# A change to a kernel

A Trainium2 kernel in raw Bass. Each change is traced through the code before it is run; then its result is given, and at the end why.

## The inputs

From the reference program:

~~~python
D_MODEL = 1024
BATCH = 1
SEQ = 256
DEPTH = 1
HEAD_DIM = 64
DIL_GROUPS = ((128, 1), (512, 4), (2048, 16))
A_HEADS_PER_GROUP = 4
A_HEADS = A_HEADS_PER_GROUP * len(DIL_GROUPS)
A_OUT = A_HEADS_PER_GROUP * HEAD_DIM
B_HEADS = 4
B_V_DIM = 2 * HEAD_DIM
B_OUT = B_HEADS * B_V_DIM
C_HEADS = 4
C_OUT = C_HEADS * HEAD_DIM
IDX_HEADS = 8
IDX_DIM = 64
TOPK_MAX = 256
D_FF = 2816
NUM_BUCKETS = 32
MAX_DISTANCE = 2048
BIAS_HEADS = A_HEADS + B_HEADS + C_HEADS
Q_BLOCK = 128
RMS_EPS = 1e-6
A_QKV_COLS = 3 * A_HEADS * HEAD_DIM
B_QK_COLS = 4 * B_HEADS * HEAD_DIM
B_V_COLS = B_HEADS * B_V_DIM
C_COLS = C_HEADS * HEAD_DIM + 2 * HEAD_DIM
IDX_COLS = IDX_HEADS * IDX_DIM + IDX_DIM + IDX_HEADS
GATE_COLS = 3 * D_MODEL
N_IN = A_QKV_COLS + B_QK_COLS + B_V_COLS + C_COLS + IDX_COLS + GATE_COLS
CTX_LEN = 256
GRID_W = 64
HY_WIDTH = 512
HY_BANDS = 16
HY_EMB = 2 * HY_BANDS + 1
HY_FILTER_ORDER = 64
HY_DECAY_TARGET = 1e-2
HY_DECAY_SHORT = 0.3
HY_DECAY_LONG = 1.5
def setup_inputs(seed=0):
    out = dict(first_inputs(seed))
    for name, value in second_inputs(seed + 1).items():
        if name != "x":
            out[name + "_2"] = value
    return out
def setup_inputs(seed=0):
    import zlib
    import numpy as np
    out = dict(_drawn_inputs(seed))
    spreads = {}
    factors = {'diff_lambda': 3.464,
     'hy_conv_b_2': 3.187,
     'hy_ffn_b1_2': 4.201,
     'hy_ffn_b2_2': 2.736,
     'hy_freq_2': 7.518,
     'rw_ln_b_2': 7.163}
    for name, (base, spread) in spreads.items():
        noise = np.random.default_rng([zlib.crc32(name.encode()), seed]).standard_normal(out[name].shape)
        drawn = base * np.exp(spread * noise) if base else spread * noise
        out[name] = jnp.asarray(drawn.astype(out[name].dtype))
    for name, factor in factors.items():
        out[name] = (out[name] * factor).astype(out[name].dtype)
    return out
~~~

## The kernel

This version passes the check below. Parts that the changes do not touch are left out, as marked.

~~~python
import math
from contextlib import ExitStack
import concourse.bass as bass
import numpy as np
from concourse import mybir
P = 128
T = 256
TT = T // P
D = 1024
KC = D // P
D_FF = 2816
FC = D_FF // P
HD = 64
N_IN = 7880
A_COL, BQK_COL, BV_COL, C_COL, IX_COL, GATE_COL = 0, 2304, 3328, 3840, 4224, 4808
A_HEADS, B_HEADS, C_HEADS, IDX_HEADS = 12, 4, 4, 8
# ... lines 17 to 39 left out
class Stream:
    def __init__(self):
        self.src, self.first = [], {}
    def mark(self, name):
        self.first[name] = len(self.src)
# ... lines 45 to 51 left out
    def rows(self, name, w):
# ... lines 53 to 112 left out
def split_hi(nc, g, act, i):
# ... lines 114 to 117 left out
    nc.scalar.copy(g.whi[:, s % H, 0:n], g.ring[:, i % R, 0:n]).then_inc(g.hi_done, 1)
# ... lines 119 to 141 left out
    xn, ss, ps = g.xn, g.ss, g.ps
# ... lines 143 to 179 left out
class Normed:
    def __init__(self, nc, g, S, src, xn, j):
        self.nc, self.g, self.S, self.src, self.xn, self.j = nc, g, S, src, xn, j
# ... lines 183 to 219 left out
    def act_hi(self, act, q):
        act.wait_ge(self.S["n_scaled"], q + 1)
        self.nc.scalar.copy(self.place(0, q), self.g.xquarter[:]).then_inc(self.S["n_hi"], 1)
# ... lines 223 to 229 left out
        self.nc, self.g, self.S, self.src, self.gain, self.pair, self.first = nc, g, S, src, gain, pair, first
# ... lines 231 to 244 left out
        nc, g, S = self.nc, self.g, self.S
# ... lines 246 to 258 left out
        nc, g, S = self.nc, self.g, self.S
# ... lines 260 to 271 left out
def setup_phase(nc, g, I):
    with ExitStack() as ctx:
        S = Sems(nc, ctx, "setup")
        rows = ctx.enter_context(nc.sbuf_tensor("vec_rows", [P, 2, P], F32))
# ... lines 276 to 282 left out
        def _(act):
            def put(dst, src):
                act.dma_start(dst, src).then_inc(S["rows"], 16)
# ... lines 286 to 289 left out
            for names, counts, start, half in ((VEC_A, VEC_A_ROWS, ROW_A, 0), (VEC_B, VEC_B_ROWS, ROW_B, 1)):
                for n, k in zip(names, counts):
                    r0 = start[n]
                    if n == "qk_gain":
                        flat = I[n].rearrange("l a b e -> (l a b) e")
# ... lines 295 to 299 left out
                    flat = I[n].rearrange(f"{' '.join(letters)} -> ({' '.join(letters)})")
# ... lines 301 to 318 left out
        def _(pe):
            pe.wait_ge(S["rows"], n_rows[0])
            nc.tensor.transpose(g.ps[:, 0, 0:NA], rows[0:NA, 0, :], g.ident[0:NA, 0:NA])
            nc.tensor.transpose(g.ps[:, 1, 0:NB], rows[0:NB, 1, :], g.ident[0:NB, 0:NB]).then_inc(S["cols"], 1)
# ... lines 323 to 343 left out
def ffn_phase(nc, g, name, gain_row, beside=None):
    with ExitStack() as ctx:
        S = Sems(nc, ctx, name)
# ... lines 347 to 352 left out
        xt, ps = g.xt2, g.ps
        first = g.stream.first[name]
# ... lines 355 to 379 left out
        def _(pe):
            entry.pe(pe)
            for k in range(2 * pairs):
# ... lines 383 to 386 left out
                bank = ps[:, 2 * (m % 2) + u, :]
# ... lines 388 to 453 left out
        def _(dve):
# ... lines 455 to 462 left out
            def evacuate(k):
# ... lines 464 to 470 left out
                wait_used(g, dve, first + k)
# ... lines 472 to 490 left out
QT_CHUNKS = ([(A_COL + P * i, "qk_gain", 0 if i < 6 else 1) for i in range(12)]
# ... lines 492 to 495 left out
def mixer_phase(nc, g):
    with ExitStack() as ctx:
        S = Sems(nc, ctx, "mix")
        def sb(name, shape):
            return ctx.enter_context(nc.sbuf_tensor(name, shape, F32))
        pr = sb("proj", [P, TT, N_IN])
        ps = g.ps
        in0 = g.stream.first["w_in"]
        n_in = g.stream.first["w_branch_a"] - in0
        with ExitStack() as inner:
# ... lines 506 to 520 left out
            def copy_out(k):
                c0 = 256 * k
# ... lines 523 to 525 left out
            def _(act):
                entry.act(act)
                act.wait_ge(S1["rstd"], 1)
                def copy(k):
                    wait_used(g, act, in0 + k)
                    dst, src = copy_out(k)
                    for t in range(TT):
                        ins = nc.scalar.activation(dst[:, t], src[:, t], ACT.Copy, scale=g.ss[:, 6 + t:7 + t])
                    ins.then_inc(S1["copied"], 1)
# ... lines 535 to 542 left out
def mixer_attention(nc, g, pr):
    with ExitStack() as ctx:
        S = Sems(nc, ctx, "att")
        def sb(name, shape):
            return ctx.enter_context(nc.sbuf_tensor(name, shape, F32))
        ps = g.ps
        qt = sb("qt", [P, len(QT_CHUNKS), T])
        hs = sb("head_sums", [P, TT, 48])
        with ExitStack() as inner:
# ... lines 552 to 567 left out
            def _(act):
                for n, (t, c0, heads, h0) in enumerate(parts):
                    if n >= 2:
                        act.wait_ge(S1["summed"], n - 1)
                    nc.scalar.activation(sq[:, n % 2, 0:heads * HD], pr[:, t, c0:c0 + heads * HD], ACT.Square).then_inc(S1["squared"], 1)
                def evacuate(q):
# ... lines 574 to 580 left out
                    else:
                        nc.scalar.copy(qt[:, i, :], src).then_inc(S1["evac"], 1)
# ... lines 583 to 589 left out
            def scaled(n):
                t, c0, heads, h0 = parts[n]
# ... lines 592 to 599 left out
            def _(dve):
                for t in range(TT):
                    c0 = IX_COL + 512
                    nc.vector.tensor_copy(twice[:, t, 1, :].rearrange("p (a e) -> p a e", a=2),
                                          pr[:, t, c0:c0 + HD].unsqueeze(1).to_broadcast([P, 2, HD])).then_inc(S1["twice"], 1)
# ... lines 605 to 615 left out
                for n in range(BIAS_HEADS // 2):
                    dve.wait_ge(S1["flip_ps"], n + 1)
                    nc.vector.tensor_copy(bias_pairs[:, n], ps[:, 4 + n % 4, :]).then_inc(S1["flipped"], 1)
                    if n == 3:
                        dve.wait_ge(S1["unit0"], 3)
                        dve.wait_ge(S1["unit1"], 3)
                        for t in range(TT):
                            c0 = C_COL + 256
                            nc.vector.tensor_copy(twice[:, t, 0, :].rearrange("p (a e) -> p a e", a=2),
                                                  pr[:, t, c0:c0 + HD].unsqueeze(1).to_broadcast([P, 2, HD])).then_inc(S1["twice"], 1)
                dve.wait_ge(S1["flipped"], BIAS_HEADS // 2)
            @block.tensor
            def _(pe):
# ... lines 629 to 634 left out
                for q, i in enumerate(order):
                    c0 = QT_CHUNKS[i][0]
# ... lines 637 to 641 left out
                    if single:
                        pe.wait_ge(S1["twice"], TT if c0 > C_COL + 256 else 2 * TT)
# ... lines 644 to 660 left out
def index_scores(nc, g, pr, qt, score):
    with ExitStack() as ctx:
        S = Sems(nc, ctx, "idx")
        def sb(name, shape):
            return ctx.enter_context(nc.sbuf_tensor(name, shape, F32))
        relu = sb("relu", [P, 2, 2, T])
        wix = sb("wix", [P, TT, IDX_HEADS])
        ps = g.ps
# ... lines 669 to 671 left out
        def _(pe):
            for i, (t, m) in enumerate(pairs):
# ... lines 674 to 680 left out
                mm.then_inc(S["raw"], 1)
        @block.scalar
        def _(act):
            for i, (t, m) in enumerate(pairs):
                nk = causal_keys(t)[0]
                act.wait_ge(S["raw"], i + 1)
# ... lines 687 to 691 left out
        def _(dve):
            ch = Chain(dve, S["dve"])
            c0 = IX_COL + IDX_HEADS * HD + HD
# ... lines 695 to 729 left out
def softmax_units(nc, g, pr, qt, score, keep):
    with ExitStack() as ctx:
        S = Sems(nc, ctx, "sm")
        def sb(name, shape):
            return ctx.enter_context(nc.sbuf_tensor(name, shape, F32))
# ... lines 735 to 738 left out
        ps, o = g.ps, g.o
# ... lines 740 to 764 left out
        def _(pe):
# ... lines 766 to 790 left out
            def outputs(i):
# ... lines 792 to 795 left out
                for j in range(n_turn[u]):
                    for kt in range(t + 1):
# ... lines 798 to 802 left out
                        first = n == 0 if joint else kt == 0
# ... lines 804 to 815 left out
        def _(act):
            def copy_turned(i):
# ... lines 818 to 823 left out
                nc.scalar.copy(pt[:, i % 2, 0:n, :], src).then_inc(S["pt"], 1)
# ... lines 825 to 925 left out
def column_product(nc, g, pe, i, bank, entry=None):
# ... lines 927 to 942 left out
def turn_rows(nc, g, pe, S, src, dst_name, n, bank0=0):
# ... lines 944 to 957 left out
def turned_hi(nc, g, act, S, pair, dst_name, n, bank0=0):
    for q in range(TT * n // 4):
        act.wait_ge(S[dst_name + "_turned"], q + 1)
        nc.scalar.copy(*turned_place(g, pair[0], q, n, bank0)).then_inc(S[dst_name + "_hi"], 1)
def turned_lo(nc, g, dve, S, pair, dst_name, n, bank0=0):
# ... lines 963 to 967 left out
def mixer_out(nc, g, pr):
    with ExitStack() as ctx:
        S = Sems(nc, ctx, "mo")
        def sb(name, shape):
            return ctx.enter_context(nc.sbuf_tensor(name, shape, F32))
        ps, o = g.ps, g.o
# ... lines 974 to 997 left out
        def _(act):
            def hi_o(q):
# ... lines 1000 to 1003 left out
                else:
                    nc.scalar.copy(dst, from_).then_inc(S["ot_hi"], 1)
# ... lines 1006 to 1009 left out
            def hi_y(q):
                act.wait_ge(S["yt_turned"], q + 1)
                nc.scalar.copy(*turned_y(0, q)).then_inc(S["yt_hi"], 1)
# ... lines 1013 to 1041 left out
        def _(dve):
# ... lines 1043 to 1072 left out
            for t in range(TT):
                o3 = o[:, t, 256:768].rearrange("p (h e) -> p h e", e=P)
                v.tensor_tensor(o3, o3, st[:, t, 0:4].unsqueeze(2).to_broadcast([P, 4, P]), ALU.mult).then_inc(S["b_normed"], 1)
# ... lines 1076 to 1152 left out
def token_product(nc, g, pe, lhs, i0, n_tiles, k0=0):
# ... lines 1154 to 1162 left out
def allocate(nc, ctx, g):
    def sb(name, shape):
        return ctx.enter_context(nc.sbuf_tensor(name, shape, F32))
    g.ps = ctx.enter_context(nc.psum_tensor("ps", [P, 8, 512], F32))
# ... lines 1167 to 1173 left out
    g.hi_done, g.tiles_split, g.split_used = (
        ctx.enter_context(nc.semaphore(n)) for n in ("hi_done", "tiles_split", "split_used"))
# ... lines 1176 to 1190 left out
def first_block(nc, g, I, ctx, dump=None):
    with ExitStack() as mine:
        def sb(name, shape):
            return mine.enter_context(nc.sbuf_tensor(name, shape, F32))
# ... lines 1195 to 1224 left out
CH = 32
# ... lines 1226 to 1239 left out
    for k, (c0, c1) in enumerate(IN2_PARTS):
# ... lines 1241 to 1249 left out
class Modulation:
    steps = {k: 2 if k in (2, 5, 8, 11, 14) else 1 for k in range(2, 21)}
    TAPS, NORM, LAST, SPEC = 6, 12, 13, 14
    def __init__(self, nc, g, I, S, ctx, name):
        def sb(nm, shape, scope=ctx):
            return scope.enter_context(nc.sbuf_tensor(f"{name}_{nm}", shape, F32))
        self.nc, self.g, self.I, self.S, self.ps = nc, g, I, S, g.ps
# ... lines 1257 to 1262 left out
        self.csil, self.rows, self.sel = sb("csil", [P, KC, 32]), sb("mod_rows", [P, 2, 256]), sb("mod_sel", [P, 2])
# ... lines 1264 to 1275 left out
        I, S = self.I, self.S
# ... lines 1277 to 1298 left out
        S = self.S
# ... lines 1300 to 1303 left out
        S, ps, mm_, fz = self.S, self.ps, self.nc.tensor.matmul, self.fz
# ... lines 1305 to 1391 left out
    def act_end(self, act):
        act.wait_ge(self.S["post_turned"], 1)
        self.nc.scalar.copy(self.post_rows[:], self.ps[0:2 * KC, 3, 0:P]).then_inc(self.S["post_rows"], 1)
    def act_start(self, act):
        S, nc, g = self.S, self.nc, self.g
# ... lines 1397 to 1399 left out
    def act(self, act, k):
        S, nc = self.S, self.nc
        for i in self.of.get(k, ()):
# ... lines 1403 to 1405 left out
            nc.scalar.copy(self.rows[:, i % 2, :], self.ps[:, 4 + i % 2, 0:256]).then_inc(S["mod_rows"], 1)
# ... lines 1407 to 1421 left out
        S, tt = self.S, self.nc.gpsimd.tensor_tensor
# ... lines 1423 to 1431 left out
        S, g, ps, v, arg, k2 = self.S, self.g, self.ps, self.nc.vector, self.arg, self.k2
# ... lines 1433 to 1465 left out
    def dve_end(self, dve, ch):
        S, g, v = self.S, self.g, self.nc.vector
        dve.wait_ge(S["mod_turned"], self.n_tiles)
        m3 = g.mod[:].rearrange("p (m r) -> p m r", r=2)
        v.tensor_tensor(m3, self.ps[:, 6, 0:96].rearrange("p (m r) -> p m r", r=2),
                        col(g, "mod_b_2", 0, 48).unsqueeze(2).to_broadcast([P, 48, 2]), ALU.add).then_inc(S["mod_read"], 1)
# ... lines 1472 to 1481 left out
def feature_product(g, nc, pe, S, i0, n_chunks, x, banks=4, after={}):
# ... lines 1483 to 1502 left out
def mix_neighbours(v, ch, dst, src, own, prev, nxt, add=None):
# ... lines 1504 to 1514 left out
    def __init__(self, nc, g, I, S, sb, keys, banks, squares=None):
        self.nc, self.g, self.I, self.S, self.keys, self.banks = nc, g, I, S, keys, banks
# ... lines 1517 to 1557 left out
def context_phase(nc, g, I, z):
    with ExitStack() as ctx:
        S = Sems(nc, ctx, "ctx")
        def sb(name, shape):
            return ctx.enter_context(nc.sbuf_tensor(name, shape, F32))
        raw = sb("ctx_raw", [P, 9, T])
# ... lines 1564 to 1584 left out
        def _(act):
# ... lines 1586 to 1588 left out
            def copy_out(k):
                for n in range(2 * k, min(2 * k + 2, 9)):
                    wait_feature(g, act, S, i0, n, 8)
                    nc.scalar.copy(raw[:, n, :], g.ps[:, n % 4, 0:T]).then_inc(S["fcopied"], 1)
# ... lines 1593 to 1625 left out
def project_phase(nc, g, I, z, zh, yh):
    with ExitStack() as ctx:
        S = Sems(nc, ctx, "proj2")
        def sb(name, shape):
            return ctx.enter_context(nc.sbuf_tensor("pj_" + name, shape, F32))
        raw = sb("raw", [P, 4, T])
# ... lines 1632 to 1635 left out
        ps, hs = g.ps, g.hs
# ... lines 1637 to 1692 left out
        def _(act):
            def copy_out(k):
                for n in (2 * k, 2 * k + 1):
# ... lines 1696 to 1698 left out
                    nc.scalar.copy(raw[:, n % 4, :], ps[:, n % banks, 0:T]).then_inc(S["fcopied"], 1)
                if k == 5:
                    act.wait_ge(S["zturn"], 1)
                    for t in range(TT):
                        nc.scalar.copy(zt[:, t], ps[:, 4 + t, :]).then_inc(S["zt"], 1)
# ... lines 1704 to 1711 left out
        def _(dve):
            ch = Chain(dve, S["dve"])
            v = nc.vector
            def mix(n):
                dve.wait_ge(S["fcopied"], n + 1)
                f = features[n]
                if f < HYC:
                    ins = mix_neighbours(v, ch, zh[:, f, :], raw[:, n % 4, :], col(g, "hy_conv_w_2", HYC + f),
                                         col(g, "hy_conv_w_2", f), col(g, "hy_conv_w_2", 2 * HYC + f), col(g, "hy_conv_b_2", f))
                else:
                    c = f - HYC
                    ins = mix_neighbours(v, ch, z[:, c, :], raw[:, n % 4, :], g.own[:, c:c + 1],
                                         col(g, "rw_mu_2", c), col(g, "rw_mu_2", RWC + c))
                ins.then_inc(S["mixed"], 1)
            def multiply(h):
                cols = slice(T * h, T * h + T)
# ... lines 1728 to 1762 left out
def recurrence_phase(nc, g, I, z, store, ctx_only, name):
    with ExitStack() as ctx:
        def sb(n, shape):
            return ctx.enter_context(nc.sbuf_tensor(f"{name}_{n}", shape, F32))
# ... lines 1767 to 1770 left out
        if not ctx_only:
            part |= {"g1": sb("g1", [P, PAIRS, T]), "g2": sb("g2", [P, TT, RW_HEADS, P])}
        st = sb("state", [P, NCH, PAIRS, HD])
        for d in range(2):
            recurrence_inputs(nc, g, I, z, ar, bk, tok, pc, store, part, st, ctx_only, f"{name}{d}", d)
            recurrence_chunks(nc, g, ar, bk, tok, pc, store, part, ctx_only, f"{name}{d}", d)
        recurrence_states(nc, g, store, part, st, ctx_only, f"{name}1", 1)
def recurrence_inputs(nc, g, I, z, ar, bk, tok, pc, store, part, st, ctx_only, name, d):
    with ExitStack() as ctx:
        S = Sems(nc, ctx, name + "i")
        def sb(nm, shape):
            return ctx.enter_context(nc.sbuf_tensor(f"{name}i_{nm}", shape, F32))
# ... lines 1783 to 1786 left out
        ps, kk = g.ps, g.kk
        turn0 = 2 if d else 6
        before = States(nc, g, S, store, part, st, ctx_only, 0) if d else None
# ... lines 1790 to 1793 left out
        def chunked(x):
            return x.rearrange("p c (n s) -> p c n s", s=CH)
        def onward(x):
            return x[:, ::-1] if d else x
        first, last = (CH - 1, 0) if d else (0, CH - 1)
        later, sooner = (slice(0, CH - 1), slice(1, CH)) if d else (slice(1, CH), slice(0, CH - 1))
# ... lines 1800 to 1830 left out
        def _(act):
# ... lines 1832 to 1845 left out
            for j in range(d, 4):
                for t in range(TT):
                    act.wait_ge(S["tokturn"], q + 1)
                    dst = store["v"][:, t, :] if j == 0 else tok[:, j - 1, t, :]
                    nc.scalar.copy(dst, ps[:, turn0 + q % 2, :]).then_inc(S["tokcopy"], 1)
                    q += 1
        @block.gpsimd
        def _(pool):
# ... lines 1854 to 1860 left out
            p_.tensor_tensor(chunked(ebk[:, 0]), chunked(bk[:, :, 0, :]), pc[:].unsqueeze(3).to_broadcast([P, PAIRS, NCH, CH]),
                             ALU.mult).then_inc(S["ready"], 1)
            if not ctx_only:
# ... lines 1864 to 1870 left out
        def _(dve):
# ... lines 1872 to 1895 left out
            ch.add(v.tensor_copy(chunked(ar[:, :, 0, :])[:, :, :, first], chunked(kk[:])[:, :, :, first]))
# ... lines 1897 to 1908 left out
            v.tensor_tensor(chunked(ebk[:, 1]), chunked(bk[:, :, 1, :]), pc[:].unsqueeze(3).to_broadcast([P, PAIRS, NCH, CH]),
                            ALU.mult).then_inc(S["ready"], 1)
            if not ctx_only:
                ch(v.tensor_tensor(ar[:, :, 1, :], r, grown[:], ALU.mult))
            if d and not ctx_only:
                before.dve_outputs(dve)
            if not ctx_only:
                dve.wait_ge(S["keys_kept"], 1)
CHUNK_ROUNDS = 10
def recurrence_chunks(nc, g, ar, bk, tok, pc, store, part, ctx_only, name, d):
    with ExitStack() as ctx:
        def sb(nm, shape):
            return ctx.enter_context(nc.sbuf_tensor(f"{name}c_{nm}", shape, F32))
        S = Sems(nc, ctx, name + "c")
        ps, v = g.ps, nc.vector
        tm, rm, vtok = part["tm"], part["rm"], store["v"]
        n_raw = 96 if ctx_only else 160
        wide = HD if ctx_only else HD + CH
        raw = sb("raw", [P, 2, 4, 5 * CH])
        off = sb("off", [P, 2, 4, CH])
        spread = sb("spread", [P, 2, 2, 4, P])
        off_s, p3_s = sb("off_s", [P, 2, 4, P]), sb("p3_s", [P, 2, 4, P])
        flipped = sb("flipped", [P, 2, 3, 4, CH])
        addend, two = sb("addend", [P, 2, 2, 4, CH]), sb("two", [P, 2, 2, 4, CH])
        yt3 = sb("yt3", [P, 2, 4, CH])
        f1, coupled, ftil = (sb(nm, [P, 2, 4, wide]) for nm in ("f1", "coupled", "ftil"))
        km = coupled[:, :, :, 0:HD]
        g2c = None if ctx_only else sb("g2c", [P, 2, 4, CH])
        eye = g.pat[:, 0:CH]
        its = [(t, h4) for t in range(TT) for h4 in range(2)]
        by_dve = [4, 2, 2, 2, 1, 0, 0, 1, 1 if ctx_only else 2, 1 if ctx_only else 2]
        block = ctx.enter_context(nc.Block(no_gpsimd_drain=True))
        def order():
            for it in range(0, len(its), 2):
                for r in range(CHUNK_ROUNDS):
                    for j in range(2):
                        yield its[it + j], r, it + j
        def group(i):
            return slice(CH * i, CH * i + CH)
        def evacuated(n, r):
            return (n // 2) * sum(by_dve) + sum(by_dve[:r])
        def head_columns(h4, hs):
            h = 4 * h4 + 2 * (hs % 2) + hs // 2
            return slice(HD * h, HD * h + HD)
        def bank(h4, r):
# ... lines 1954 to 1959 stand in the diff
            for (t, h4), r, n in order():
# ... lines 1961 to 1966 stand in the diff
                    for c in range(4):
                        for hs in (0, 2, 1, 3):
                            e, k = hs // 2, hs % 2
                            half, pr = slice(HD * e, HD * e + HD), 2 * h4 + k
                            tok_c = slice(P * t + CH * c, P * t + CH * c + CH)
                            a, bb = ar[half, pr, :, tok_c], bk[half, pr, :, tok_c]
                            out = ps[group(c), 4 * h4 + e, 256 * k:256 * k + n_raw]
                            mm_(out[:, 0:64], a[:, 0], bb[:, 0:2], start=True, stop=True)
                            if ctx_only:
                                mm = mm_(out[:, 64:96], bb[:, 0], a[:, 0], start=True, stop=True)
                            else:
                                mm_(out[:, 64:128], bb[:, 0], a[:, 0:2], start=True, stop=True)
                                mm = mm_(out[:, 128:160], bb[:, 1], a[:, 1], start=True, stop=True)
                elif r == 1:
                    a16, b16 = raw[:, s, :, 0:CH], raw[:, s, :, 2 * CH:3 * CH]
                    for hs in range(4):
                        mm_(out[group(hs), 0:P], b16[:, hs], spread[:, s, 0, hs], start=True, stop=True)
                    for hs in range(4):
                        mm_(out[group(hs), P:2 * P], a16[:, hs], spread[:, s, 1, hs], start=True, stop=True)
                    for hs in range(4):
                        mm = mm_(out[group(hs), 2 * P:3 * P], eye, spread[:, s, 1, hs], start=True, stop=True)
                elif r == 2:
                    a2, b2, yt1 = flipped[:, s, 0], flipped[:, s, 1], flipped[:, s, 2]
                    for c in range(4):
                        mm_(out[group(c), 0:P], yt1[:, c], spread[:, s, 0, c], start=True, stop=True)
                    for c in range(4):
                        mm_(out[group(c), P:2 * P], a2[:, c], spread[:, s, 1, c], start=True, stop=False)
                    for c in range(4):
                        mm_(out[group(c), P:2 * P], eye, g.ident[:], start=False, stop=True)
                    for c in range(4):
                        mm = mm_(out[group(c), 2 * P:3 * P], b2[:, c], spread[:, s, 0, c], start=True, stop=True)
                elif r == 3:
                    y2, b4 = two[:, s, 0], two[:, s, 1]
                    for hs in range(4):
                        mm_(out[group(hs), 0:P], y2[:, hs], spread[:, s, 0, hs], start=True, stop=True)
                    for hs in range(4):
                        mm_(out[group(hs), P:2 * P], b4[:, hs], spread[:, s, 1, hs], start=True, stop=False)
                    for hs in range(4):
                        mm = mm_(out[group(hs), P:2 * P], eye, g.ident[:], start=False, stop=True)
                elif r == 4:
                    for c in range(4):
                        mm = mm_(out[group(c), 0:P], yt3[:, s, c], spread[:, s, 1, c], start=True, stop=True)
                elif r == 5:
                    if not ctx_only:
                        pe.wait_ge(S[f"joined{h4}"], n // 2 + 1)
                    for hs in range(4):
                        right = tok[:, 1, t, head_columns(h4, hs)] if ctx_only else f1[:, s, hs]
                        mm = mm_(out[:, wide * hs:wide * hs + wide], spread[:, s, 0, hs], right, start=True, stop=True)
# ... lines 2015 to 2019 left out
                elif r == 7:
                    pe.wait_ge(S[f"coupled{h4}"], n // 2 + 1)
                    for hs in range(4):
                        mm = mm_(out[:, wide * hs:wide * hs + wide], spread[:, s, 0, hs], coupled[:, s, hs], start=True, stop=True)
# ... lines 2024 to 2026 left out
                        mm = mm_(out[:, wide * hs:wide * hs + wide], p3_s[:, s, hs], ftil[:, s, hs], start=True, stop=True)
                else:
                    for hs in range(4):
                        for c in range(4):
                            e, k = hs // 2, hs % 2
                            rows, half, cols = group(c), slice(HD * e, HD * e + HD), head_columns(h4, hs)
                            out = ps[half, 4 * h4 + c, :]
                            mm_(out[:, 96 * k:96 * k + wide], tok[rows, 0, t, cols], ftil[rows, s, hs], start=True, stop=True)
                            mm = mm_(out[:, 192 + HD * k:192 + HD * k + HD], km[rows, s, hs], vtok[rows, t, cols],
                                     start=True, stop=True)
                mm.then_inc(S[f"pe{h4}"], 1)
            if not ctx_only:
                pe.wait_ge(S["g2_spread"], len(its))
        def slots(h4, r):
            return ps[:, bank(h4, r), 0:4 * wide].rearrange("p (h n) -> p h n", h=4)
# ... lines 2042 to 2050 stand in the diff
                elif r == 6:
                    act.wait_ge(S[f"pe{h4}"], CHUNK_ROUNDS * (n // 2) + 7)
                    nc.scalar.copy(coupled[:, s], slots(h4, r)).then_inc(S[f"coupled{h4}"], 1)
                else:
                    act.wait_ge(S[f"evacuated{h4}"], evacuated(n + 2, 0))
                    nc.scalar.copy(rm[:, 4 * t:4 * t + 4, 2 * h4:2 * h4 + 2],
                                   ps[:, b:b + 4, 192:320].rearrange("p c (k e) -> p c k e", k=2)).then_inc(S[f"rm_copied{h4}"], 1)
            act.wait_ge(S["rm_copied0"], 2)
            act.wait_ge(S["rm_copied1"], 2)
        @block.gpsimd
        def _(pool):
            tt, copy = nc.gpsimd.tensor_tensor, nc.gpsimd.tensor_copy
            def expand(n):
                t, s = its[n]
                pool.wait_ge(S[f"evacuated{s}"], evacuated(n, 1))
                tt(addend[:, s, 0], raw[:, s, :, 0:CH], eye.unsqueeze(1).to_broadcast([P, 4, CH]), ALU.add
                   ).then_inc(S[f"expanded{s}"], 1)
                for hs in range(4):
                    ins = tt(off_s[:, s, hs].rearrange("p (c j) -> p c j", c=4), off[:, s, hs].unsqueeze(1).to_broadcast([P, 4, CH]),
                             g.blkmask[:].rearrange("p (c j) -> p c j", c=4), ALU.mult)
                ins.then_inc(S[f"expanded{s}"], 1)
                if not ctx_only:
                    if n >= 2:
                        pool.wait_ge(S[f"evacuated{s}"], evacuated(n - 2, 8))
                    kt = tok[:, 1, t, 256 * s:256 * s + 256].rearrange("p (k e n) -> p e k n", k=2, e=2)
                    copy(f1[:, s, :, 0:HD].rearrange("p (e k) n -> p e k n", e=2), kt)
                    copy(f1[:, s, :, HD:wide], raw[:, s, :, 96:128]).then_inc(S[f"joined{s}"], 1)
                for hs in range(4):
                    ins = tt(p3_s[:, s, hs].rearrange("p (c j) -> p c j", c=4), raw[:, s, hs, CH:2 * CH].unsqueeze(1).to_broadcast([P, 4, CH]),
                             g.blkmask[:].rearrange("p (c j) -> p c j", c=4), ALU.mult)
                ins.then_inc(S[f"expanded{s}"], 1)
            def expand_g2(n):
                t, h4 = its[n]
                pool.wait_ge(S[f"evacuated{h4}"], evacuated(n, 9))
                for hs in range(4):
                    ins = tt(part["g2"][:, t, 4 * h4 + hs].rearrange("p (c j) -> p c j", c=4), g2c[:, h4, hs].unsqueeze(1).to_broadcast([P, 4, CH]),
                             g.blkmask[:].rearrange("p (c j) -> p c j", c=4), ALU.mult)
                ins.then_inc(S["g2_spread"], 1)
            expand(0)
            expand(1)
            for pr in range(PAIRS):
                tt(tm[:, :, pr], g.ident2[:].unsqueeze(1).to_broadcast([P, NCH, HD]),
                   pc[:, pr].unsqueeze(2).to_broadcast([P, NCH, HD]), ALU.mult).then_inc(S["diagonal"], 1)
            if not ctx_only:
                expand_g2(0)
                expand_g2(1)
            expand(2)
            expand(3)
            if not ctx_only:
                expand_g2(2)
                expand_g2(3)
        @block.vector
        def _(dve):
            ch = Chain(dve, S["dve"])
            for s in range(2):
                ch(v.tensor_scalar(addend[:, s, 1], eye.unsqueeze(1).to_broadcast([P, 4, CH]), -1.0, None, ALU.mult))
            for (t, h4), r, n in order():
                b, s = 4 * h4, h4
                if not by_dve[r]:
                    continue
                dve.wait_ge(S[f"pe{h4}"], CHUNK_ROUNDS * (n // 2) + r + 1)
                done = S[f"evacuated{h4}"]
                flat = ps[:, bank(h4, r), :]
                if r == 0:
                    own = ps[:, b:b + 2, :].rearrange("p e (k n) -> p (e k) n", k=2)
                    v.tensor_tensor(raw[:, s, :, 0:n_raw], own[:, :, 0:n_raw], g.masks[:, d, 0:n_raw].unsqueeze(1).to_broadcast([P, 4, n_raw]),
                                    ALU.mult).then_inc(done, 1)
                    for k, c0 in enumerate((0, 64)):
                        v.tensor_tensor(spread[:, s, k].rearrange("p h (c j) -> p h c j", c=4),
                                        own[:, :, c0:c0 + CH].unsqueeze(2).to_broadcast([P, 4, 4, CH]),
# ... lines 2121 to 2147 stand in the diff
                    kt = tok[:, 2, t, 256 * h4:256 * h4 + 256].rearrange("p (k e n) -> p e k n", k=2, e=2)
                    ins = v.tensor_tensor(km[:, s].rearrange("p (e k) n -> p e k n", e=2),
                                          slots(h4, r)[:, :, 0:HD].rearrange("p (e k) n -> p e k n", e=2), kt, ALU.add)
                    if not ctx_only:
                        ins.then_inc(done, 1)
                        if n >= 2:
                            dve.wait_ge(S["g2_spread"], n - 1)
                        ins = v.tensor_tensor(g2c[:, s], slots(h4, r)[:, :, HD:wide], raw[:, s, :, 128:160], ALU.add)
                else:
                    if n < 2:
                        dve.wait_ge(S["diagonal"], PAIRS)
                    part_tm = tm[:, 4 * t:4 * t + 4, 2 * h4:2 * h4 + 2]
                    out = ps[:, b:b + 4, 0:192].rearrange("p c (k n) -> p c k n", k=2)
                    ins = v.tensor_tensor(part_tm, out[:, :, :, 0:HD], part_tm, ALU.add)
                    if not ctx_only:
                        ins.then_inc(done, 1)
                        own = slice(P * t, P * t + P)
                        ins = v.tensor_tensor(part["g1"][:, 2 * h4:2 * h4 + 2, own].rearrange("p k (c j) -> p k c j", c=4),
                                              ps[:, b:b + 4, 0:192].rearrange("p c (k n) -> p k c n", k=2)[:, :, :, HD:wide],
                                              ar[:, 2 * h4:2 * h4 + 2, 1, own].rearrange("p k (c j) -> p k c j", c=4), ALU.add)
                ins.then_inc(done, 1)
class States:
    def __init__(self, nc, g, S, store, part, st, ctx_only, d):
        self.nc, self.g, self.S, self.store, self.part, self.st, self.ctx_only, self.d = nc, g, S, store, part, st, ctx_only, d
        self.moves = NCH if ctx_only else NCH - 1
    def chunk(self, n):
        return NCH - 1 - n if self.d else n
    def pe_step(self, pe, n):
        nc, S, st, ps, part = self.nc, self.S, self.st, self.g.ps, self.part
# ... lines 2177 to 2186 left out
        if self.ctx_only:
# ... lines 2188 to 2194 left out
        for pr in range(PAIRS):
            for par in range(2):
                lo = HD * par
                mm = nc.tensor.matmul(ps[CH * c:CH * c + CH, par, 256 * t + HD * pr:256 * t + HD * pr + HD],
                                      part["g1"][lo:lo + HD, pr, CH * k:CH * k + CH], st[lo:lo + HD, n, pr],
# ... lines 2200 to 2202 left out
    def dve_start(self):
        if self.ctx_only:
# ... lines 2205 to 2213 left out
    def dve_outputs(self, dve):
        dve.wait_ge(self.S["y"], 1)
        for t in range(TT):
            for par in range(2):
                dst = self.store["y"][:, t, :].rearrange("p (c two e) -> p two c e", two=2, e=HD)[:, par]
# ... lines 2219 to 2223 left out
def recurrence_states(nc, g, store, part, st, ctx_only, name, d):
    with ExitStack() as ctx:
        S = Sems(nc, ctx, name + "s")
        states = States(nc, g, S, store, part, st, ctx_only, d)
        normed = Normed(nc, g, S, g.x, g.xn, 0) if ctx_only else None
# ... lines 2229 to 2241 left out
        def _(dve):
# ... lines 2243 to 2249 left out
            if not ctx_only:
                states.dve_outputs(dve)
def merge_phase(nc, g, I, z, yh, store):
    with ExitStack() as ctx:
        S = Sems(nc, ctx, "mg")
        def sb(name, shape):
            return ctx.enter_context(nc.sbuf_tensor("mg_" + name, shape, F32))
# ... lines 2257 to 2266 left out
        ps, v = g.ps, nc.vector
        i0, hy0, rw0, out0 = (g.stream.first[n] for n in ("w_gates", "hy_proj", "rw_proj", "w_out_2"))
# ... lines 2269 to 2310 left out
        def _(act):
# ... lines 2312 to 2323 left out
            nc.scalar.copy(g.xt2[0][:, 0:4], yh[:]).then_inc(S["yh_hi"], 1)
# ... lines 2325 to 2327 left out
            for t in range(TT):
                nc.scalar.copy(*branch_rows(0, t)).then_inc(S["yt_hi"], 1)
# ... lines 2330 to 2340 left out
        def _(dve):
# ... lines 2342 to 2349 left out
            for t in range(TT):
                m3 = st[:, t, 0].unsqueeze(2).to_broadcast([P, RW_HEADS, HD])
# ... lines 2352 to 2360 left out
            for t in range(TT):
                c3 = cen[:, t].rearrange("p (h e) -> p h e", e=HD)
                ch(v.tensor_tensor(c3, c3, st[:, t, 2].unsqueeze(2).to_broadcast([P, RW_HEADS, HD]), ALU.mult))
# ... lines 2364 to 2372 left out
            for t in range(TT):
                y3 = y[:, t].rearrange("p (h e) -> p h e", e=HD)
                ch(v.tensor_tensor(y3, vt[:, t].rearrange("p (h e) -> p h e", e=HD), st[:, t, 3].unsqueeze(2).to_broadcast([P, RW_HEADS, HD]), ALU.mult))
# ... lines 2376 to 2380 left out
            for t in range(TT):
                bank = ps[:, 4 + 2 * t:6 + 2 * t, :].rearrange("p b n -> p (b n)")
                v.tensor_tensor(mixed[:, t], bank, gates[:, t, 0:D], ALU.mult).then_inc(S["hy_read"], 1)
# ... lines 2384 to 2389 left out
            for t in range(TT):
                bank = ps[:, 4 + 2 * t:6 + 2 * t, :].rearrange("p b n -> p (b n)")
                ch(v.tensor_tensor(tmp[:, t], bank, gates[:, t, D:2 * D], ALU.mult))
# ... lines 2393 to 2401 left out
            for t in range(TT):
                bank = ps[:, 4 + 2 * t:6 + 2 * t, :].rearrange("p b n -> p (b n)")
                ch(v.scalar_tensor_tensor(tmp[:, t], bank, ss[:, 4 + t:5 + t], post[:], ALU.mult, ALU.mult))
# ... lines 2405 to 2408 left out
def load_expert_tile(nc, g, sp, I, e, j, n):
    slot = expert_slot(g, n)
    if j < 2 * KC:
        w = I[("exp_w1_2", "exp_w3_2")[j // KC]][0].rearrange("e (k p) f -> p (e k) f", p=P)
        src = w[:, bass.ds(KC * e + j % KC, 1), :]
        dst = slot.unsqueeze(1)
# ... lines 2415 to 2418 left out
def router_phase(nc, g, I, xet, mt, aff):
    with ExitStack() as ctx:
        S = Sems(nc, ctx, "rt")
        def sb(name, shape):
            return ctx.enter_context(nc.sbuf_tensor("rt_" + name, shape, F32))
# ... lines 2424 to 2427 left out
        ps, v = g.ps, nc.vector
# ... lines 2429 to 2468 left out
        def _(dve):
# ... lines 2470 to 2485 left out
            for t in range(TT):
                v.tensor_tensor(pick[:, t], mt[:, t].unsqueeze(2).to_broadcast([P, NE, CAP]),
                                iota[:].unsqueeze(1).to_broadcast([P, NE, CAP]), ALU.is_equal).then_inc(S["pick"], 1)
# ... lines 2489 to 2492 left out
def expert_phase(nc, g, I, xet, mt, aff, out_dram):
    with ExitStack() as ctx:
        S = Sems(nc, ctx, "ex")
        def sb(name, shape):
            return ctx.enter_context(nc.sbuf_tensor("ex_" + name, shape, F32))
# ... lines 2498 to 2502 left out
        ps, v = g.ps, nc.vector
# ... lines 2504 to 2509 left out
        def _(sp):
# ... lines 2511 to 2519 left out
            for t in range(TT):
                sp.wait_ge(S["done"], t + 1)
# ... lines 2522 to 2570 left out
        def _(act):
            with act.Fori(0, NE) as e:
# ... lines 2573 to 2575 left out
                nc.scalar.copy(wselt[:], ps[:, 6, 0:T]).then_inc(S["wselt"], 1)
                act.wait_ge(S["hturn"], e + 1)
                nc.scalar.copy(ht[:], ps[:, 6, :].rearrange("p (c q) -> p c q", c=4)).then_inc(S["ht"], 1)
                act.wait_ge(used, e * TPE + TPE)
                nc.scalar.copy(ye[:], ps[:, 7, :]).then_inc(S["ye"], 1)
# ... lines 2581 to 2587 left out
        def _(dve):
# ... lines 2589 to 2614 left out
            for t in range(TT):
                bank = ps[:, 2 * t:2 * t + 2, :].rearrange("p b n -> p (b n)")
                ch(v.scalar_tensor_tensor(tmp[:, t], bank, ss[:, 4 + t:5 + t], post[:], ALU.mult, ALU.mult))
                v.tensor_tensor(g.x[:, t], g.x[:, t], tmp[:, t], ALU.add).then_inc(S["done"], 1)
def second_block(nc, g, I, out_dram, dump=None):
    with ExitStack() as ctx:
        def sb(name, shape):
            return ctx.enter_context(nc.sbuf_tensor(name, shape, F32))
        g.mod, g.scale, g.shift, g.own = sb("mod", [P, 96]), sb("scale", [P, 3, KC]), sb("shift", [P, 3, KC]), sb("own", [P, RWC])
        with ExitStack() as rec:
            def sr(name, shape):
                return rec.enter_context(nc.sbuf_tensor(name, shape, F32))
# ... lines 2627 to 2661 left out
def constants_2():
# ... lines 2663 to 2667 left out
    blk16 = i // 16 == j // 16
# ... lines 2669 to 2674 left out
    blkmask = p[:, None] // CH == p[None, :] // CH
# ... lines 2676 to 2709 left out
    g.I = I
# ... lines 2711 to 2724 left out
    arrays, I = {}, {}
# ... lines 2726 to 2728 left out
        I[name] = nc.dram_tensor(f"in_{name}", a.shape, mybir.dt.from_np(a.dtype), kind="ExternalInput").ap()
    for name, a in (constants() | constants_2()).items():
        arrays[name] = a
        I[name] = nc.dram_tensor(name, a.shape, mybir.dt.from_np(a.dtype), kind="ExternalInput").ap()
# ... lines 2733 to 2736 left out
~~~

## The check

Each version is built for the chip and then run in the instruction-level simulator with its race detector on. The run must end, and the outputs must be finite and agree with the reference within bounds. A version can fail by a data race, a semaphore race, a deadlock, NaN or inf, wrong values, a read of memory that it has not written, or a refusal by the build. The simulator fills memory that was never written with NaN and refuses most reads of bytes that still belong to an earlier tile. The race detector takes semaphore waits and drains, with what follows from them, as order. Queue order serves between TensorE's matmuls and transposes, except in the row-tile case below; on another engine it does not order a compute instruction's write after an earlier compute instruction's read, whatever the distance. It also counts as data races, when nothing orders them, two engines on one PSUM bank and 32-partition quadrant, reads included; two matmuls from different row tiles of one tiling mode into one bank and quadrant; and two Pool instructions in which different Q7 cores both read or both write the same 16 partitions, the cores being counted from each operand's start partition. A wait on an engine's compute instruction covers its earlier compute instructions. Most reads of SBUF or PSUM bytes last written under another tensor's name are refused, padding included.

## Change 1, to the kernel above

~~~diff
--- before.py
+++ after.py
@@ -1954,6 +1954,15 @@
             return 4 * h4 + 3 - r % 2
         def spread_mask(x, n):
             return x.rearrange("p (c j) -> p c j", c=4).unsqueeze(1).to_broadcast([P, n, 4, CH])
+        def spread_places(s, r):
+            first, k0, n = {1: (0, 0, 8), 2: (P, 0, 8), 3: (P, 1, 4), 4: (0, 0, 4)}[r]
+            return (ps[:, bank(s, r), first:first + CH * n].rearrange("p (m j) -> p m j", j=CH),
+                    spread[:, s].rearrange("p k m (c j) -> p (k m) c j", c=4)[:, 4 * k0:4 * k0 + n])
+        def spread_low(s, r):
+            packed, places = spread_places(s, r)
+            n, rows = packed.shape[1], slice(0, HD)
+            mask = g.blkmask[rows, 0:HD].rearrange("p (c j) -> p c j", c=2).unsqueeze(1).to_broadcast([HD, n, 2, CH])
+            return v.tensor_tensor(places[rows, :, 0:2], packed[rows].unsqueeze(2).to_broadcast([HD, n, 2, CH]), mask, ALU.mult)
         @block.tensor
         def _(pe):
             mm_ = nc.tensor.matmul
@@ -1961,6 +1970,8 @@
                 s, out = h4, ps[:, bank(h4, r), :]
                 if r or n >= 2:
                     pe.wait_ge(S[f"evacuated{h4}"], evacuated(n, r))
+                if 2 <= r <= 5:
+                    pe.wait_ge(S[f"spread_high{h4}"], 4 * (n // 2) + r - 1)
                 if r == 0:
                     if n >= 2:
                         pe.wait_ge(S[f"rm_copied{h4}"], n // 2)
@@ -2042,9 +2053,16 @@
         @block.scalar
         def _(act):
             for (t, h4), r, n in order():
-                if r not in (5, 6, 9):
+                if r not in (1, 2, 3, 4, 5, 6, 9):
                     continue
                 b, s = 4 * h4, h4
+                if r < 5:
+                    packed, places = spread_places(s, r)
+                    act.wait_ge(S[f"pe{h4}"], CHUNK_ROUNDS * (n // 2) + r + 1)
+                    for c in (2, 3):
+                        ins = nc.scalar.copy(places[group(c), :, c], packed[group(c)])
+                    ins.then_inc(S[f"spread_high{h4}"], 1)
+                    continue
                 if r == 5:
                     act.wait_ge(S[f"pe{h4}"], CHUNK_ROUNDS * (n // 2) + 6)
                     nc.scalar.copy(f1[:, s], slots(h4, r)).then_inc(S[f"f1_copied{h4}"], 1)
@@ -2121,27 +2139,19 @@
                                         spread_mask(g.blk16[:, d ^ k], 4), ALU.mult).then_inc(done, 1)
                     ins = v.tensor_tensor(off[:, s], own[:, :, 0:CH], g.masks[:, d, 160:192].unsqueeze(1).to_broadcast([P, 4, CH]), ALU.mult)
                 elif r == 1:
-                    v.tensor_tensor(spread[:, s].rearrange("p k c (h j) -> p (k c) h j", h=4),
-                                    flat[:, 0:2 * P].rearrange("p (m j) -> p m j", j=CH).unsqueeze(2).to_broadcast([P, 8, 4, CH]),
-                                    spread_mask(g.blkmask[:], 8), ALU.mult).then_inc(done, 1)
+                    spread_low(s, r).then_inc(done, 1)
                     ins = v.tensor_tensor(flipped[:, s], flat[:, 0:3 * P].rearrange("p (k c j) -> p k c j", k=3, c=4),
                                           g.pat[:, 64:160].rearrange("p (k j) -> p k j", k=3).unsqueeze(2).to_broadcast([P, 3, 4, CH]), ALU.add)
                 elif r == 2:
                     dve.wait_ge(S[f"expanded{h4}"], 3 * (n // 2) + 1)
                     v.tensor_tensor(two[:, s].rearrange("p k h j -> p (k h j)"), flat[:, 0:2 * P],
                                     addend[:, s].rearrange("p k h j -> p (k h j)"), ALU.add).then_inc(done, 1)
-                    ins = v.tensor_tensor(spread[:, s].rearrange("p k h (c j) -> p (k h) c j", c=4),
-                                          flat[:, P:3 * P].rearrange("p (m j) -> p m j", j=CH).unsqueeze(2).to_broadcast([P, 8, 4, CH]),
-                                          spread_mask(g.blkmask[:], 8), ALU.mult)
+                    ins = spread_low(s, r)
                 elif r == 3:
                     v.tensor_copy(yt3[:, s].rearrange("p c j -> p (c j)"), flat[:, 0:P]).then_inc(done, 1)
-                    ins = v.tensor_tensor(spread[:, s, 1].rearrange("p c (h j) -> p c h j", h=4),
-                                          flat[:, P:2 * P].rearrange("p (c j) -> p c j", j=CH).unsqueeze(2).to_broadcast([P, 4, 4, CH]),
-                                          spread_mask(g.blkmask[:], 4), ALU.mult)
+                    ins = spread_low(s, r)
                 elif r == 4:
-                    ins = v.tensor_tensor(spread[:, s, 0].rearrange("p h (c j) -> p h c j", c=4),
-                                          flat[:, 0:P].rearrange("p (h j) -> p h j", j=CH).unsqueeze(2).to_broadcast([P, 4, 4, CH]),
-                                          spread_mask(g.blkmask[:], 4), ALU.mult)
+                    ins = spread_low(s, r)
                 elif r == 7:
                     ins = v.tensor_tensor(ftil[:, s], slots(h4, r), f1[:, s], ALU.add)
                 elif r == 8:
~~~

### Trace

1. The diff, hunk by hunk.
   - Hunk 1 adds `spread_places(s, r)`, which pairs a packed PSUM view of `bank(s, r)` with a 4-D view of `spread[:, s]`. It also adds `spread_low(s, r)`, a VectorE multiply on partitions 0:64, column blocks 0 and 1.
   - Hunk 2 adds a TensorE wait on `spread_high{h4}` for rounds 2 to 5.
   - Hunk 3 gives ScalarE rounds 1 to 4: a wait on `pe{h4}`, two copies on partitions 64:96 and 96:128, and one increment of `spread_high{h4}`.
   - Hunk 4 replaces VectorE's full-height spread writes of rounds 1 to 4 by `spread_low`. The other VectorE instructions of those rounds stay.

2. Are the views equal to the old ones? The old round 1 took `flat[:, 0:2 * P]` into all of `spread[:, s]`; the tuple (0, 0, 8) gives columns 0:256 and entries 0:8. The old round 2 took `flat[:, P:3 * P]`; (P, 0, 8) gives 128:384. Round 3 took `flat[:, P:2 * P]` into `spread[:, s, 1]`; (P, 1, 4) gives 128:256 and entries 4:8. Round 4 took `flat[:, 0:P]` into `spread[:, s, 0]`; (0, 0, 4) gives 0:128 and entries 0:4. All four match.

3. Shapes and legality. In `spread_low` the output is [64, n, 2, 32], and both `packed[rows].unsqueeze(2).to_broadcast([HD, n, 2, CH])` and the mask have that shape. Only one input is in PSUM. The ScalarE copy moves [32, n, 32] to [32, n, 32] with both operands at partition 64 or 96, in fp32. ScalarE may read PSUM and write SBUF.

4. Who supplies the zeros outside the written blocks? The low multiply covers rows 0:64 with columns 0:64, zeros included. Rows 0:64 with columns 64:128, and the off-diagonal blocks of rows 64:128, are no longer written in rounds 1 to 4. Round 0 writes all of `spread[:, s, k]` for k = 0 and 1, as [P, 4, 4, CH] under `spread_mask(g.blk16[:, d ^ k], 4)`. If `g.blk16` keeps its support inside 16-wide diagonal blocks, it is inside the 32-wide ones too. Round 0 runs for every n, so the remaining blocks then hold zero. The construction of the two planes of `g.blk16` is left out, so the zeros are only likely.

5. Semaphore counts for `spread_high0`. It serves n = 0 and n = 2. For n = 0 ScalarE increments in rounds 1, 2, 3 and 4, reaching 1, 2, 3, 4. TensorE's wait `4 * (n // 2) + r - 1` asks 1 at r = 2, 2 at r = 3, 3 at r = 4 and 4 at r = 5. For n = 2 the waits are 5, 6, 7, 8 and the increments reach 5 to 8. `spread_high1` does the same with n = 1 and 3. One engine alone increments each, and only the last of the two copies does; a wait on it covers the first. How `Sems` makes a new name is left out.

6. Can it deadlock? ScalarE in round r waits for `pe{h4}` at `CHUNK_ROUNDS * (n // 2) + r + 1`, for n = 0, r = 1 the value 2, which TensorE's round 1 gives. TensorE's round 1 needs only `evacuated` from VectorE's round 0. TensorE's round 2 then needs ScalarE's round 1. TensorE, ScalarE and VectorE follow `order()`, so the chain among them only goes forward. VectorE's counts stay as `by_dve` says: 2, 2, 2, 1 increments in rounds 1 to 4.

7. Is `spread` itself raced? ScalarE's round 1 write follows TensorE's round 1 reads through `pe`, and that round followed VectorE's round 0 through `evacuated(n, 1)`, 4 for n = 0. The next round 0 of VectorE waits for `pe` at 11, and TensorE had passed `spread_high` at 4 before round 5. Round 7 reads `spread[:, s, 0]` after that same wait. In one round VectorE writes partitions 0:64 and ScalarE 64:128, which are disjoint. SBUF is ordered.

8. Is a PSUM bank overwritten under ScalarE's read? For h4 = 0, `4 * h4 + 3 - r % 2` gives bank 2 for r = 1 and 3, bank 3 for r = 2 and 4. TensorE's round 3 writes bank 2 after its round 2 wait on `spread_high0` at 1 and its own round 3 wait at 2. Round 4 into bank 3 waits for 3. TensorE against ScalarE is closed.

9. Which engines read the bank within one round? Take n = 0, r = 1, bank 2. ScalarE, after `pe0` >= 2, runs `nc.scalar.copy(places[group(c), :, c], packed[group(c)])` for c = 2 and 3, reading bank 2 in quadrants 2 and 3. VectorE, after the same `pe0` >= 2, runs `spread_low`, quadrants 0 and 1 only, so that instruction is disjoint by quadrant. Its next instruction is `v.tensor_tensor(flipped[:, s], flat[:, 0:3 * P]...`, with output [P, 3, 4, CH]: it reads bank 2 in all four quadrants.

10. Does anything order the `flipped` read with ScalarE's copies? VectorE's printed round 1 has no wait on `spread_high0`. ScalarE waits only on `pe0`; it has no wait on `evacuated0` in this branch. TensorE joins both engines later, at round 2, which orders neither against the other in round 1. The Trainium skill's PSUM page says that two engines on one bank and quadrant at once raise a collision even when both only read. The check counts this as a data race. The pair (bank 2, quadrants 2 and 3, ScalarE read, VectorE read) stays open.

11. The same in later rounds. Round 2, bank 3: VectorE's `two` addition reads `flat[:, 0:2 * P]` on 128 partitions beside ScalarE's copies of columns 128:384 in quadrants 2 and 3. Round 3, bank 2: `v.tensor_copy(yt3[:, s]..., flat[:, 0:P])` reads every quadrant beside ScalarE's copies of 128:256. The columns are disjoint there, but the rule goes by bank and quadrant. Only round 4 is split cleanly, with `spread_low` in 0 and 1 and ScalarE in 2 and 3.

12. The old ScalarE rounds differ. Rounds 5 and 6 have `by_dve` 0, so VectorE reads nothing there. Round 9 waits `evacuated(n + 2, 0)`, the end of VectorE's reads, before ScalarE reads the banks. The new rounds have no counterpart to that wait.

13. Weighing. Shapes, zeros, counts and SBUF order hold, and the values would be right with no collision. The unordered pair of step 10 exists on every schedule, in the first round 1 of the first call, and rounds 2 and 3 repeat it. The forecast is a PSUM bank conflict between ScalarE and VectorE, reported as a data race.

Verdict before the run: it fails with a data race (chance of passing: 4 in 100).

### Result

The version failed with a data race.

~~~text
PsumBankConflict: PSUM bank conflict (core 0): Activation READ(ps) and the earlier DVE READ(ps) both use PSUM bank 2, partitions 64-95, and nothing orders them: the earlier instruction is DVE instruction #645 and engine Activation is only synchronized with DVE instructions through #639.
Prior Instruction I-9529 : DVE TensorTensor out=[dt.float32@rc0c_flipped_set:[[768, 128], [1, 384]]] in=[dt.float32@ps_set+1024:[[4096, 128], [1, 384]], dt.float32@pat_set+64:[[160, 128], [32, 3], [0, 4], [1, 32]]] op=AluOpType.add  update:S[rc0c_evacuated0]++1
Current Instruction I-9392 : ACT TensorCopy wait:S[rc0c_pe0]>=2 out=[dt.float32@rc0c_spread_set+131136:[[2048, 32], [128, 8], [1, 32]]] in=[dt.float32@ps_set+263168:[[4096, 32], [1, 256]]] 
~~~

## Trying a fix

Steps 9 to 11 found it: DVE instruction #645 is the `flipped` read, Activation's copy waits only `rc0c_pe0` >= 2, and bank 2, partitions 64-95, is shared. ScalarE must wait on `evacuated{h4}` for the full-height read of rounds 1 to 3; round 4 needs nothing.

~~~diff
--- before.py
+++ after.py
@@ -2060,4 +2060,6 @@
                     packed, places = spread_places(s, r)
                     act.wait_ge(S[f"pe{h4}"], CHUNK_ROUNDS * (n // 2) + r + 1)
+                    if r < 4:
+                        act.wait_ge(S[f"evacuated{h4}"], evacuated(n, r) + 1)
                     for c in (2, 3):
                         ins = nc.scalar.copy(places[group(c), :, c], packed[group(c)])
@@ -2140,7 +2142,7 @@
                     ins = v.tensor_tensor(off[:, s], own[:, :, 0:CH], g.masks[:, d, 160:192].unsqueeze(1).to_broadcast([P, 4, CH]), ALU.mult)
                 elif r == 1:
-                    spread_low(s, r).then_inc(done, 1)
-                    ins = v.tensor_tensor(flipped[:, s], flat[:, 0:3 * P].rearrange("p (k c j) -> p k c j", k=3, c=4),
-                                          g.pat[:, 64:160].rearrange("p (k j) -> p k j", k=3).unsqueeze(2).to_broadcast([P, 3, 4, CH]), ALU.add)
+                    v.tensor_tensor(flipped[:, s], flat[:, 0:3 * P].rearrange("p (k c j) -> p k c j", k=3, c=4),
+                                    g.pat[:, 64:160].rearrange("p (k j) -> p k j", k=3).unsqueeze(2).to_broadcast([P, 3, 4, CH]), ALU.add).then_inc(done, 1)
+                    ins = spread_low(s, r)
                 elif r == 2:
                     dve.wait_ge(S[f"expanded{h4}"], 3 * (n // 2) + 1)
~~~

With `flipped` first, each of rounds 1 to 3 makes its full-height read first; for n = 0 ScalarE waits for 5, 7 and 9. `spread_low` then shares only the bank, not a quadrant. VectorE never waits for ScalarE within a round, so no cycle arises, and `by_dve` stays right. The risk is the wait in mid-round, with VectorE's next increment following in its own queue; Pool's `expanded` is already used that way. A pass is likely. Chance of passing: 88 in 100.

The patched version passed the check.

The pass confirms that the added waits and the new order of round 1 satisfy the check together; neither was run alone, and nothing was run on a chip. The patch cures the fault: each full-height read now ends before ScalarE's copies begin. It gives up the overlap of those copies with that read and keeps the one with `spread_low`. The same cure could stand as VectorE waits on `spread_high{h4}`, before full-height reads placed second.

## Why change 1 failed

The rule that decides the case, two engines on one bank and 32-partition quadrant with reads included, comes from the check's text and the Trainium skill's PSUM page. Before the change VectorE alone read these banks in rounds 1 to 4, so no such pair existed.

A chip would be harmed if the reads overlap: the PSUM page reports an error status and wrong data for ScalarE and VectorE reads of one bank and quadrant. Not run on a chip.

The trace in hindsight. The forecast was right. Steps 9 and 10 decided it and hold. Recounted: the `spread_high0` waits 1 to 4 and 5 to 8 and the views' column ranges hold.

The result settles that the build accepted the operands and that the first report came from round 1. The pairs of rounds 2 and 3 in step 11 were not reached; the patched version orders both by waits. Step 4 leaned on the unprinted construction of the `g.blk16` planes, and step 5 on how `Sems` makes a name. The patched version leaves round 0 as it was and passed the comparison with the reference, which supports both.

To carry over. When part of a PSUM evacuation moves to a second engine, list every remaining access of that bank by the first engine, not just the split instruction, and find what orders each pair that shares a 32-partition quadrant, even if both only read. A wait serves, directly or through a third engine.
